# A change to a kernel

A Trainium2 kernel in raw Bass. Each change is traced through the code before it is run; then its result is given, and at the end why.

## The inputs

From the reference program:

~~~python
D_MODEL = 1024
BATCH = 1
SEQ = 512
DEPTH = 1
N_HEADS = 8
HEAD_DIM = 64
ATTN_WIDTH = N_HEADS * HEAD_DIM
IDX_HEADS = 4
IDX_DIM = 64
TOPK_MAX = 256
Q_BLOCK = 128
POOL_WINDOWS = (2, 4, 8, 16)
POOL_GROUPS = 4
POOL_GROUP_DIM = 128
POOL_WIDTH = POOL_GROUPS * POOL_GROUP_DIM
D_FF = 2816
CONV_WIDTH = 3
EPS = 1e-6
N_MOD = 6
IN_SIZES = (ATTN_WIDTH, ATTN_WIDTH, ATTN_WIDTH,
            IDX_HEADS * IDX_DIM, IDX_DIM, IDX_HEADS,
            POOL_WIDTH,
            D_MODEL, D_MODEL)
IN_TOTAL = sum(IN_SIZES)
kernel_name = "hybrid_dsa_pool_convffn_block"
_drawn_inputs = setup_inputs
def setup_inputs(seed: int = 0) -> dict:
    key = jax.random.key(seed)
    ks = jax.random.split(key, 20)
    f = jnp.float32
    D = D_MODEL
    nrm = lambda k, shape, fan: jax.random.normal(k, shape, f) * (fan ** -0.5)
    return {
        "x": jax.random.normal(ks[0], (BATCH, SEQ, D), f),
        "c": jax.random.normal(ks[1], (BATCH, D), f),
        "w_ada": nrm(ks[2], (DEPTH, D, N_MOD * D), D) * 0.5,
        "b_ada": jax.random.normal(ks[3], (DEPTH, N_MOD * D), f) * 0.02,
        "norm1_g": 1.0 + 0.05 * jax.random.normal(ks[4], (DEPTH, D), f),
        "w_in": nrm(ks[5], (DEPTH, D, IN_TOTAL), D),
        "q_norm_g": 1.0 + 0.05 * jax.random.normal(ks[6], (DEPTH, HEAD_DIM), f),
        "k_norm_g": 1.0 + 0.05 * jax.random.normal(ks[7], (DEPTH, HEAD_DIM), f),
        "w_attn_br": nrm(ks[8], (DEPTH, ATTN_WIDTH, D), ATTN_WIDTH),
        "w_pool_grp": nrm(ks[9], (DEPTH, POOL_GROUPS, POOL_GROUP_DIM, POOL_GROUP_DIM), POOL_GROUP_DIM),
        "pool_scale": 1.0 + 0.1 * jax.random.normal(ks[10], (DEPTH, POOL_WIDTH), f),
        "w_pool_br": nrm(ks[11], (DEPTH, POOL_WIDTH, D), POOL_WIDTH),
        "w_out": nrm(ks[12], (DEPTH, D, D), D),
        "norm2_g": 1.0 + 0.05 * jax.random.normal(ks[13], (DEPTH, D), f),
        "w_up": nrm(ks[14], (DEPTH, D, 2 * D_FF), D),
        "conv_w": nrm(ks[15], (DEPTH, CONV_WIDTH, 2 * D_FF), CONV_WIDTH),
        "conv_b": jax.random.normal(ks[16], (DEPTH, 2 * D_FF), f) * 0.02,
        "w_down": nrm(ks[17], (DEPTH, D_FF, D), D_FF),
    }
def setup_inputs(seed=0):
    import zlib
    import numpy as np
    out = dict(_drawn_inputs(seed))
    spreads = {}
    factors = {'norm1_g': 3.005,
     'q_norm_g': 8.0,
     'k_norm_g': 8.0,
     'pool_scale': 3.569,
     'norm2_g': 3.736,
     'conv_b': 8.0}
    for name, (base, spread) in spreads.items():
        noise = np.random.default_rng([zlib.crc32(name.encode()), seed]).standard_normal(out[name].shape)
        drawn = base * np.exp(spread * noise) if base else spread * noise
        out[name] = __import__('jax').numpy.asarray(drawn.astype(out[name].dtype))
    for name, factor in factors.items():
        out[name] = (out[name] * factor).astype(out[name].dtype)
    return out
~~~

## The kernel

This version passes the check below. Parts that the changes do not touch are left out, as marked.

~~~python
from contextlib import ExitStack
import concourse.bass as bass
from concourse import mybir
F32 = mybir.dt.float32
F32R = mybir.dt.float32r
ALU = mybir.AluOpType
ACT = mybir.ActivationFunctionType
AX_X = mybir.AxisListType.X
P = 128
S, D, FF = 512, 1024, 2816
H, HD = 8, 64
IH = 4
# ... lines 13 to 15 left out
NT = S // P
KD = D // P
KA = H * HD // P
# ... lines 19 to 21 left out
WU = KD * P
# ... lines 23 to 30 left out
NSTAGE = 3
# ... lines 32 to 39 left out
SLOTS = STEPS + 5
ORDER = (0, 3, 1, 2)
FILLERS = tuple((kind, m + n) for kind, m in (("gp", 2), ("pb", 0), ("gp", 4), ("pb", 2), ("gp", 6), ("pb", 4),
# ... lines 43 to 48 stand in the diff
    pair, r = divmod(t, 2 * NT)
    return 2 * pair + r % 2, ORDER[r // 2]
def finished(t):
    pair, e = divmod(t - 2 * NT - 3, 2 * NT)
    return (pair, e) if pair >= 0 and e < 2 else None
def filler(t):
    return FILLERS[t // 2], "low" if t % 2 else "high"
# ... lines 56 to 61 left out
class Schedule:
    def __init__(self):
        self.items = []
        self.last_use = []
        self.open = {}
        self.units = []
        self.item_of = []
        self.unit = {}
        self.chunk = {}
# ... lines 71 to 81 stand in the diff
        return len(self.items) - 1
    def split(self, item, part, name=None):
        self.units.append((self.items[item][4] - self.items[item][3], part))
        self.item_of.append(item)
        self.last_use[item] = ("unit", len(self.units))
        if name is not None:
            self.unit[name] = len(self.units) - 1
    def opens(self, name, drain):
# ... lines 90 to 92 left out
        self.before.append(max((k for k in range(n) if self.bank[k] == b), default=None))
        self.bank.append(b)
        self.chunk[name] = n
        self.drains.append(drain)
    def product(self, kind, m):
# ... lines 98 to 103 left out
        w, c0, nk, drain, together = SOURCES[kind]
        if m % together == 0:
            self.open[kind] = self.stage(w, (c0 + m * P,), 0, nk, together)
        self.split(self.open[kind], m % together, (kind, m))
        self.opens((kind, m), drain)
def schedule():
    s = Schedule()
    for kind, n in (("qi", 2), ("kw", 1), ("q", KA), ("u", KA), ("v", KA)):
        for m in range(n):
            s.product(kind, m)
# ... lines 114 to 123 stand in the diff
        if m + 4 < KD:
            s.product("ga", m + 4)
# ... lines 126 to 128 left out
    for m in range(KF):
        item = s.stage("up", (m * P, FF + m * P), 0, KD, 1)
        for part, kind in enumerate(("ua", "ub")):
            s.split(item, part, (kind, m))
            s.opens((kind, m), "dve")
    for m in range(0, KD, 2):
        for k0 in range(0, KF, KD):
            k1 = min(k0 + KD, KF)
            item = s.stage("down", (m * P,), k0, k1, 2)
# ... lines 138 to 142 left out
def build_layer(nc, x, c, w_ada, b_ada, norm1_g, w_in, q_norm_g, k_norm_g, w_attn_br, w_pool_grp, pool_scale,
                w_pool_br, w_out, norm2_g, w_up, conv_w, conv_b, w_down, out):
    sch = schedule()
    drained_count = []
    so_far = {"act": 0, "dve": 0}
    for who in sch.drains:
        so_far[who] += 1
        drained_count.append((who, so_far[who]))
    ada = w_ada[0].rearrange("(k p) n -> p k n", p=P)
# ... lines 152 to 160 left out
    with ExitStack() as ctx:
# ... lines 162 to 172 left out
        stage = place("stage", [P, NSTAGE, 2 * WU], F32)
        ident = place("ident", [P, P], F32)
        ones = place("ones", [P, P], F32)
# ... lines 176 to 178 left out
        csil = place("csil", [P, KD], F32)
        qgain = place("qgain", [P, 1], F32)
        mod = place("mod", [P, 6 * KD], F32)
# ... lines 182 to 197 left out
        def arena(name, shape, dt, kb):
            return place(name, shape, dt, base + int(kb * K1))
# ... lines 200 to 233 left out
        macc = arena("macc", [P, D], F32, 103)
        nrm = arena("nrm", [P, 2, S], F32, 97)
        diag = arena("diag", [P, NT, P], F32, 101)
        merged = arena("merged", [P, 2, KD, S], F32R, 16)
        tga = arena("tga", [P, 4, S], F32, 48)
# ... lines 239 to 244 stand in the diff
        ya = arena("ya", [P, 2, S], F32, 88)
        yb = arena("yb", [P, 2, S], F32, 92)
        ost = arena("ost", [P, 2, NT, P], F32, 96)
# ... lines 248 to 258 stand in the diff
        ada_end_in = sem("ada_end_in")
        stage_in = [sem(f"stage_in{n}") for n in range(NSTAGE)]
# ... lines 261 to 264 left out
        low = sem("low")
        used = sem("used")
# ... lines 267 to 276 left out
        mean_ok = sem("mean_ok")
        root_ok = sem("root_ok")
# ... lines 279 to 285 stand in the diff
        mod_col = sem("mod_col")
        mod_ok = sem("mod_ok")
# ... lines 288 to 342 left out
        class Progress:
            def __init__(self, eng, step):
                self.eng, self.step, self.n, self.last = eng, step, {}, None
            def did(self, ins, signal=None):
                signal = self.step if signal is None else signal
                self.n[id(signal)] = self.n.get(id(signal), 0) + 1
                ins.then_inc(signal, 1)
                self.last = (signal, self.n[id(signal)])
                return self.last
            def settle(self, mark=None):
                signal, n = mark or self.last
                self.eng.wait_ge(signal, n)
        def bank(name):
            return banks[sch.bank[sch.chunk[name]]]
        def await_chunk(eng, name):
            eng.wait_ge(used, sch.unit[name] + 1)
# ... lines 359 to 368 left out
        for n, item in enumerate(sch.items):
            slot_total[n % NSTAGE] += 16 * (len(item[2]) if item[0] == "w" else 1)
            landed.append(slot_total[n % NSTAGE])
        def await_item(eng, n):
            eng.wait_ge(stage_in[n % NSTAGE], landed[n])
        def unit_source(n):
            nk, part = sch.units[n]
            item = sch.item_of[n]
            if item is None:
                return wgrp[:, part:part + 1, :]
            slot = stage[:, item % NSTAGE, :]
            if len(sch.items[item][2]) == 2:
                return slot[:, part * WU:part * WU + nk * P].rearrange("p (k n) -> p k n", n=P)
            wide = sch.items[item][5] * P
            return slot[:, 0:nk * wide].rearrange("p (k n) -> p k n", n=wide)[:, :, part * P:(part + 1) * P]
# ... lines 384 to 387 left out
        @block.sync
        def _(sp):
# ... lines 390 to 403 stand in the diff
                        sp.dma_start(slot[:, part * WU:(part + 1) * WU].rearrange("p (k n) -> p k n", n=P),
                                     weights[w][:, k0:k1, c0:c0 + P]).then_inc(stage_in[n % NSTAGE], 16)
# ... lines 406 to 408 left out
                sp.dma_start(slot[:, 0:(k1 - k0) * wide].rearrange("p (k n) -> p k n", n=wide),
                             weights[w][:, k0:k1, c0:c0 + wide]).then_inc(stage_in[n % NSTAGE], 16)
# ... lines 411 to 421 left out
            sp.dma_start(crow[:, :], c[0].rearrange("(k p) -> k p", p=P)).then_inc(c_in, 16)
            for t in range(NT):
                sp.dma_start(xn[:, t, :], x[0, t * P:(t + 1) * P, :]).then_inc(x_in, 16)
            load_first(0, 0)
            for r, src in ((V_ADA, b_ada), (V_NORM1, norm1_g), (V_NORM2, norm2_g), (V_POOL, pool_scale)):
                v = src[0].rearrange("(k p) -> k p", p=P)
                sp.dma_start(rows[r:r + v.shape[0], 0, :], v).then_inc(rows_in, 16)
            load_first(0, 1)
            for r, src in ((V_Q, q_norm_g), (V_K, k_norm_g)):
                for half in range(2):
                    sp.dma_start(rows[r:r + 1, 0, half * HD:(half + 1) * HD], src).then_inc(rows_in, 16)
            load_first(1, 0)
            taps = conv_w[0].rearrange("j (m p) -> (j m) p", p=P)
            sp.dma_start(rows[:, 1, :], taps[0:P, :]).then_inc(rows_in, 16)
            sp.dma_start(rows[0:TAPS * 2 * KF - P, 2, :], taps[P:TAPS * 2 * KF, :]).then_inc(rows_in, 16)
            sp.dma_start(rows[TAPS * 2 * KF - P:(TAPS + 1) * 2 * KF - P, 2, :],
                         conv_b[0].rearrange("(m p) -> m p", p=P)).then_inc(rows_in, 16)
            sp.dma_start(wgrp[:, :, :], w_pool_grp[0].rearrange("g c d -> c g d")).then_inc(wgrp_in, 16)
            for q in range(1, KD // 2):
# ... lines 441 to 447 stand in the diff
                        load_last(q)
                load_item(n)
            for m in range(KD):
                sp.wait_ge(out_ok, m + 1)
                sp.dma_start(out_v[:, :, m * P:(m + 1) * P], ost[:, m % 2, :, :]).then_inc(stored[m % 2], 16)
            for n in range(2):
                sp.wait_ge(stored[n], 16 * (KD // 2))
        @block.gpsimd
        def _(pool):
# ... lines 457 to 459 left out
            pool.memset(ones[:, :], 1.0).then_inc(consts, 1)
# ... lines 461 to 476 left out
            def low_parts(upto):
                while summed[0] < upto:
                    n = summed[0]
                    pool.wait_ge(high, n + 1)
                    if n >= NRING:
                        pool.wait_ge(used, n - NRING + 1)
                    pool.tensor_tensor(unit_split(n, 1), unit_source(n), unit_split(n, 0).bitcast(F32),
                                       ALU.subtract).then_inc(low, 1)
                    summed[0] += 1
            adds = [0]
            def window_sums(g):
# ... lines 488 to 493 left out
                src, have = u[g % 2], 1
                while have < WINDOWS[g]:
# ... lines 496 to 506 left out
                    src, have = dst, 2 * have
# ... lines 508 to 511 left out
            def k_low(m):
                pool.wait_ge(k_hi, m + 1)
                pool.tensor_tensor(kT[:, 1, m, :], kraw[:, m, :], kT[:, 0, m, :].bitcast(F32),
# ... lines 515 to 537 stand in the diff
            window_sums(1)
            pooled_low(0)
            through(("v", 1))
            window_sums(2)
            through(("v", 2))
            pooled_low(1)
            window_sums(3)
            through(("mg", 1))
            through(("k", 2))
            pooled_low(2)
            through(("k", 3))
            pooled_low(3)
            through(("gp", 1))
            k_low(0)
            k_low(1)
# ... lines 553 to 562 stand in the diff
                if m > 1:
                    pool.wait_ge(x2_add, m - 1)
                pool.tensor_tensor(sqsum[:, :], sqsum[:, :], sq2[:, m % 2, :], ALU.add).then_inc(x2_add, 1)
            low_parts(len(sch.units))
        @block.scalar
        def _(act):
            me = Progress(act, act_step)
            made = [0]
            def high_parts(upto):
                while made[0] < min(upto, len(sch.units)):
# ... lines 573 to 575 left out
                    else:
                        await_item(act, sch.item_of[n])
                    if n >= NRING:
                        act.wait_ge(used, n - NRING + 1)
                        act.wait_ge(low, n - NRING + 1)
# ... lines 581 to 599 left out
            for k in range(KD):
                if k % 2 == 0:
                    act.wait_ge(x_t, k + 1)
                    me.did(act.activation(xT[:, k, :], (SC + PT)[k % 4][:, :], ACT.Copy), x_kept[0])
            act.wait_ge(mean_ok, 1)
            me.did(act.activation(tstat[:, 2, :], tstat[:, 1, :], ACT.Sqrt), root_ok)
            for half in range(2):
                act.wait_ge(mod_first, 1)
# ... lines 608 to 614 stand in the diff
                                          bias=mod[:, shift * KD + k:shift * KD + k + 1]), h_hi)
            h_high(0, 0)
# ... lines 617 to 657 left out
            def k_spread(m):
                src = stat[:, 2, :].rearrange("p (t h) -> p t h", h=2 * H)[:, :, H + 2 * m:H + 2 * m + 2]
# ... lines 660 to 671 left out
            def pooled_high(g):
                act.wait_ge(p_ok, g + 1)
                if g >= 2:
                    act.wait_ge(used, sch.unit["mg", g - 2] + 1)
# ... lines 676 to 727 left out
            def gate(n):
                chunk(("ga", n))
                if n == 0:
                    act.wait_ge(used, sch.unit["pb", KD - 1] + 1)
# ... lines 732 to 734 left out
            for t in range(SLOTS):
# ... lines 736 to 751 left out
                if 3 <= t < STEPS + 3:
# ... lines 753 to 756 left out
                    me.did(act.activation(pT[:, (t - 3) % 2, 0, 0:n], PT[(t - 3) % 2][:, 0:n], ACT.Copy), pt_hi)
                if t and filler(t - 1)[1] == "low":
                    kind, m = filler(t - 1)[0]
                    if kind == "gp":
                        pool_gate(m)
                    if kind == "ga":
                        gate(m)
# ... lines 764 to 777 stand in the diff
                me.did(act.activation(merged[:, 0, m, :], msum[:, m % 2, :], ACT.Copy, scale=0.5), m_hi)
            load_mid(0)
            load_mid(1)
# ... lines 781 to 789 left out
            for m in range(KD):
                chunk(("wo", m))
                await_drained(act, ("wo", m))
                if m == 0:
                    act.wait_ge(m_lo, KD)
# ... lines 795 to 802 stand in the diff
            me.did(act.activation(tstat[:, 2, :], tstat[:, 1, :], ACT.Sqrt), root_ok)
            h_high(1, 3)
            def last_tap(kind, m, y):
                col = m if kind == "ua" else KF + m
                chunk((kind, m))
                me.did(act.activation(y[:, m % 2, :], bank((kind, m))[:, :], ACT.Identity,
# ... lines 809 to 823 left out
            for m in range(0, KD, 2):
                for n in range(sch.unit["dn", m] - 4, sch.unit["dn", m] + 2):
                    act.wait_ge(used, n + 1)
# ... lines 827 to 833 left out
        def _(dve):
# ... lines 835 to 846 left out
            def mod_row_of(j, k):
                q, r = divmod(k, 2)
                if j == 1:
                    if r == 0:
                        dve.wait_ge(ada_in[q][j], 16)
                    elif q == KD // 2 - 1:
# ... lines 853 to 879 stand in the diff
            def mod_vector(j):
                if j == 0:
# ... lines 882 to 889 stand in the diff
                    me.settle()
                    gain = vec[:, V_NORM1:V_NORM1 + KD] if j == 1 else vec[:, V_NORM2:V_NORM2 + KD]
                    me.did(dve.scalar_tensor_tensor(out=gs[:, j // 4, :], in0=mod[:, j * KD:(j + 1) * KD], scalar=1.0,
                                                    in1=gain, op0=ALU.add, op1=ALU.mult))
            def roots(which):
                me.did(dve.tensor_scalar(tstat[:, 1, :], tstat[:, 0, :], 1.0 / D, EPS, ALU.mult, ALU.add), mean_ok)
# ... lines 896 to 918 left out
            for k in range(1, KD, 2):
                dve.wait_ge(x_t, k + 1)
                me.did(copy_of(xT[:, k, :], (SC + PT)[k % 4][:, :]), x_kept[1])
                if k == 3:
                    mod_rows(1, 0)
# ... lines 924 to 926 left out
            for q in range(1, KD // 2):
                mod_rows(1, q)
            mod_vector(1)
# ... lines 930 to 940 stand in the diff
            low_of(kiT[0:HD, 1, :], b[0:HD, :], kiT[0:HD, 0, :], drained["dve"])
            dve.wait_ge(wi_t, 1)
            me.did(dve.tensor_scalar(wi[:, :], OB[:, WC:WC + NT * IH], IH ** -0.5, None, ALU.mult), wi_ok)
            def row_of(tensor, i):
                return tensor[:, offset(i) - P:offset(i + 1) - P]
            def index_sum(n):
                i, h = n // IH + 1, n % IH
                acc = row_of(iscore, i)
# ... lines 949 to 961 left out
            def top_rounds(n):
                for _ in range(n):
                    src = work if rounds[0] else iscore
                    me.settle()
                    found = [me.did(dve.max(top8[:, i, :], row_of(src, i))) for i in range(1, NT)]
                    for i in range(1, NT):
                        me.settle(found[i - 1])
                        me.did(dve.match_replace(out=row_of(work, i), in_to_replace=top8[:, i, :],
                                                 in_values=row_of(src, i), imm_value=TAKEN))
                    rounds[0] += 1
            for n in range(KA):
# ... lines 973 to 975 left out
                me.did(dve.scalar_tensor_tensor(out=qT[:, 1, n, :], in0=bank(("q", n))[:, :], scalar=qgain[:, 0:1],
                                                in1=qT[:, 0, n, :].bitcast(F32), op0=ALU.mult, op1=ALU.subtract),
# ... lines 978 to 983 stand in the diff
                       vS[:, :, 0, 2 * m:2 * m + 2, :], v_lo)
            def mixed(g):
                dve.wait_ge(part_hi, 4 + KA + g + 1)
                me.did(dve.scalar_tensor_tensor(out=mix[:, 1, g, :], in0=bank(("mg", g))[:, :],
                                                scalar=vec[:, V_POOL + g:V_POOL + g + 1],
                                                in1=mix[:, 0, g, :].bitcast(F32),
                                                op0=ALU.mult, op1=ALU.subtract), drained["dve"])
            def pool_mean(g):
                window = WINDOWS[g]
                src, own, mean = wsum[g % 2], u[g % 2], pmean[g % 2]
# ... lines 994 to 999 left out
                me.did(dve.tensor_tensor(mean[:, 0:window - 1], src[:, PAD:PAD + window - 1], invn[:, 0:window - 1],
                                         ALU.mult))
                me.settle()
                me.did(dve.tensor_tensor(mean[:, 0:window - 1], mean[:, 0:window - 1], own[:, PAD:PAD + window - 1],
                                         ALU.subtract), p_ok)
            def k_normed(m):
                dve.wait_ge(kroot_t, m + 1)
                me.did(dve.scalar_tensor_tensor(out=kraw[:, m, :], in0=kraw[:, m, :], scalar=vec[:, V_K:V_K + 1],
# ... lines 1008 to 1015 stand in the diff
            pool_mean(3)
            for m in range(3):
# ... lines 1018 to 1033 left out
            dve.wait_ge(sq_used, 2 * KA)
# ... lines 1035 to 1046 left out
            for t in range(SLOTS):
# ... lines 1048 to 1065 left out
                if 3 <= t < STEPS + 3:
                    n = (step_of(t - 3)[1] + 1) * P
                    slot = (t - 3) % 2
# ... lines 1069 to 1075 left out
                if t and filler(t - 1)[1] == "low" and filler(t - 1)[0][0] == "pb":
                    name = filler(t - 1)[0]
                    m = name[1]
                    await_chunk(dve, name)
                    dve.wait_ge(drained["act"], drained_count[sch.chunk["gp", m]][1])
# ... lines 1081 to 1087 stand in the diff
                                                in1=merged[:, 0, m, :].bitcast(F32), op0=ALU.mult, op1=ALU.subtract),
                       m_lo)
            for m in range(KD):
# ... lines 1091 to 1096 left out
                me.did(dve.scalar_tensor_tensor(out=msum[:, m % 2, :], in0=tga[:, m % 4, :], scalar=1.0,
                                                in1=bank(("ab", m))[:, :], op0=ALU.add, op1=ALU.mult), drained["dve"])
# ... lines 1099 to 1119 stand in the diff
            me.settle()
            roots(1)
            norm(1, 3)
            def first_taps(kind, m, y):
                col = m if kind == "ua" else KF + m
                dve.wait_ge(y_tap, 2 * m + (1 if kind == "ua" else 2))
# ... lines 1126 to 1148 left out
            for m in range(KD):
                await_chunk(dve, ("dn", m))
                me.did(dve.scalar_tensor_tensor(out=xT[:, m, :], in0=bank(("dn", m))[:, :],
                                                scalar=mod[:, 5 * KD + m:5 * KD + m + 1], in1=xT[:, m, :],
                                                op0=ALU.mult, op1=ALU.add), drained["dve"])
        @block.tensor
        def _(pe):
# ... lines 1156 to 1162 left out
            def low_products(n, out_bank, rhs, k0=0, last=True, ks=None):
                nk = sch.units[n][0]
                lo = unit_split(n, 1)
                pe.wait_ge(low, n + 1)
                for k in ks or range(nk):
                    mm = pe.matmul(out_bank[:, :], lo[:, k, :], rhs[:, 0, k0 + k, :], start=False,
                                   stop=last and k == nk - 1)
                    if k == nk - 1:
                        mm.then_inc(used, 1)
# ... lines 1172 to 1175 left out
            def first_products(names, which, lag):
                for name in names:
                    await_bank(pe, name)
                    pe.wait_ge(high, sch.unit[name] + 1)
                for k in range(KD + lag):
# ... lines 1181 to 1186 left out
                    if k >= lag:
                        for name in names:
                            pe.wait_ge(low, sch.unit[name] + 1)
                            mm = pe.matmul(bank(name)[:, :], unit_split(sch.unit[name], 1)[:, k - lag, :],
                                           hT[:, 0, k - lag, :], start=False, stop=k == KD + lag - 1)
                            if k == KD + lag - 1:
                                mm.then_inc(used, 1)
# ... lines 1194 to 1197 left out
            for k in range(KD):
                if k >= 4:
                    pe.wait_ge(x_kept[k % 2], (k - 4) // 2 + 1)
                for t in range(NT):
                    mm = pe.transpose((SC + PT)[k % 4][:, t * P:(t + 1) * P], xn[:, t, k * P:(k + 1) * P],
                                      ident[:, :])
                mm.then_inc(x_t, 1)
            def spread_roots(which):
                pe.wait_ge(diag_ok, NT * (which + 1))
                for t in range(NT):
                    mm = pe.matmul(SC[0][:, t * P:(t + 1) * P], ones[:, :], diag[:, t, :], start=True, stop=True)
                mm.then_inc(root_b, 1)
# ... lines 1210 to 1212 left out
            def row_products(q, rows_q, out_banks):
                for k in (2 * q, 2 * q + 1):
                    for half in range(2):
                        mm = pe.matmul(out_banks[half][0:1, :], csil[:, k:k + 1],
                                       rows_q[:, k % 2, half * S:(half + 1) * S], start=k == 0, stop=k == KD - 1)
                if q == KD // 2 - 1:
                    mm.then_inc(mod_first, 1)
            def row_turn(row, out_bank, n):
                pe.wait_ge(mod_row, 2 * n)
                for k in range(KD):
                    mm = pe.matmul(out_bank[:, k:k + 1], row[:, k * P:(k + 1) * P], ones[0:1, 0:1],
# ... lines 1224 to 1237 stand in the diff
            pe.wait_ge(c_silu, 1)
            pe.wait_ge(ada_in[0][0], 16)
            row_products(0, ada_first[0][0], banks[0:2])
            pe.wait_ge(rows_in, 16 * ROW_LOADS)
            pe.transpose(OB[:, 0:V_END], rows[0:V_END, 0, :], ident[0:V_END, 0:V_END])
            pe.transpose(OB[:, P:2 * P], rows[:, 1, :], ident[:, :])
            left = (TAPS + 1) * 2 * KF - P
            pe.transpose(OB[:, 2 * P:2 * P + left], rows[0:left, 2, :], ident[0:left, 0:left]).then_inc(rows_t, 1)
# ... lines 1246 to 1251 left out
            pe.wait_ge(mod_ok, 2)
            first_products((("qi", 0), ("qi", 1)), 0, 2)
            product(("kw", 0), hT)
            def wi_turn():
                pe.wait_ge(wi_row, 1)
                for t in range(NT):
                    mm = pe.transpose(OB[:, WC + t * IH:WC + (t + 1) * IH], wiT[0:IH, t * P:(t + 1) * P],
                                      ident[0:IH, 0:IH])
                mm.then_inc(wi_t, 1)
            THREE = ((0, 0), (0, 1), (1, 0))
            def index_dots(n):
# ... lines 1263 to 1267 left out
                for a, b in THREE:
                    for e in range(2):
                        r = slice(e * HD, (e + 1) * HD)
                        mm = pe.matmul(SC[e][:, 0:(i + 1) * P], qiT[r, a, h // 2, i * P:(i + 1) * P],
                                       kiT[r, b, 0:(i + 1) * P], start=(a, b) == (0, 0), stop=a == 1)
                        if a == 1:
                            mm.then_inc(i_dot, 1)
            def squares(n):
# ... lines 1276 to 1278 left out
                for t in range(NT):
                    mm = pe.matmul(OB[:, t * 2 * H + 2 * n:t * 2 * H + 2 * n + 2], sq[:, n % 2, t * P:(t + 1) * P],
                                   halves[:, :], start=True, stop=True)
                mm.then_inc(sq_used, 1)
            for n in range(KA):
# ... lines 1284 to 1286 left out
                else:
                    await_bank(pe, ("q", n))
                    high_products(sch.unit["q", n], bank(("q", n)), hT)
                    index_dots(index_steps(n)[0])
                    low_products(sch.unit["q", n], bank(("q", n)), hT)
                    index_dots(index_steps(n)[2])
# ... lines 1293 to 1298 stand in the diff
                    mm = pe.transpose(PT[m % 2][:, t * P:(t + 1) * P], vraw[:, m % 2, t * P:(t + 1) * P], ident[:, :])
                mm.then_inc(v_t, 1)
            def k_turn(m):
# ... lines 1302 to 1304 left out
                for t in range(NT):
                    mm = pe.transpose((SC + PT)[m][:, t * P:(t + 1) * P], kroot[:, m, t * P:(t + 1) * P], ident[:, :])
                mm.then_inc(kroot_t, 1)
            def group(g):
                pe.wait_ge(p_lo, g + 1)
# ... lines 1310 to 1317 stand in the diff
                v_turn(m - 1)
            product(("k", 0), hT)
            v_turn(KA - 1)
            for m in range(1, KA):
                group(m - 1)
                product(("k", m), hT)
                squares(KA + m - 1)
# ... lines 1325 to 1336 left out
            for t in range(SLOTS - 1):
                if t < STEPS and t % 2 == 0:
# ... lines 1339 to 1345 left out
                    for a, b in THREE:
                        for e in range(2):
                            r = slice(e * HD, (e + 1) * HD)
                            mm = pe.matmul(SC[e][:, 0:(i + 1) * P], qT[r, a, h // 2, i * P:(i + 1) * P],
                                           kT[r, b, h // 2, 0:(i + 1) * P], start=(a, b) == (0, 0), stop=a == 1)
                            if a == 1:
                                mm.then_inc(score, 1)
                if 3 <= t < STEPS + 3:
# ... lines 1354 to 1359 left out
                    for j in range(i + 1):
                        mm = pe.transpose(PT[(t - 3) % 2][:, j * P:(j + 1) * P],
                                          prob[:, (t - 3) % 3, j * P:(j + 1) * P], ident[:, :])
                    mm.then_inc(prob_t, 1)
# ... lines 1364 to 1369 left out
                if 4 <= t < STEPS + 4:
                    h, i = step_of(t - 4)
                    pe.wait_ge(pt_lo, t - 3)
                    if t - 4 == 1:
                        who, n = drained_count[max(k for k in range(sch.chunk[FILLERS[0]]) if sch.bank[k] == 2)]
# ... lines 1375 to 1377 left out
                    for j in range(i + 1):
                        for a, b in THREE:
                            mm = pe.matmul(HEADS[h % 2][0:HD, i * P:(i + 1) * P], vS[:, j, a, h, :],
# ... lines 1381 to 1387 stand in the diff
                    product(("ab", n), qT)
                if m + 4 < KD:
                    for n in (m + 4, m + 5):
                        product(("ga", n), hT)
            def token_squares(part):
                if part == 0:
                    pe.wait_ge(x2_add, KD - 2)
                    src = sqsum[:, :]
                else:
                    pe.wait_ge(x2_sq, KD)
                    src = sq2[:, (KD - 1) % 2, :]
                for t in range(NT):
                    mm = pe.matmul(OB[:, part * NT + t:part * NT + t + 1], src[:, t * P:(t + 1) * P], ones[:, 0:1],
                                   start=True, stop=True)
                mm.then_inc(x2_sum, 1)
# ... lines 1403 to 1405 left out
            for ks in (range(KD - 2), range(KD - 2, KD - 1), range(KD - 1, KD)):
                pe.wait_ge(m_lo, ks.stop)
# ... lines 1408 to 1418 stand in the diff
            token_squares(0)
            low_products(sch.unit[final], bank(final), merged)
# ... lines 1421 to 1433 left out
            def out_turn(m):
# ... lines 1435 to 1437 left out
                for t in range(NT):
                    mm = pe.transpose(PT[m % 2][:, t * P:(t + 1) * P], xT[:, m, t * P:(t + 1) * P], ident[:, :])
                mm.then_inc(out_t, 1)
# ... lines 1441 to 1458 left out
def kernel(**inputs):
# ... lines 1460 to 1465 left out
    for name in _INS:
        a = _np.ascontiguousarray(inputs[name])
        arrays[f"in_{name}_dram"] = a
        args.append(nc.dram_tensor(f"in_{name}_dram", a.shape, _mybir.dt.from_np(a.dtype), kind="ExternalInput").ap())
    for i, (shape, dtype) in enumerate(_OUTS):
        dt = _mybir.dt.from_np(_np.dtype(dtype))
        args.append(nc.dram_tensor(f"out_{i}_dram", shape, dt, kind="ExternalOutput").ap())
# ... lines 1473 to 1476 left out
~~~

## The check

Each version is built for the chip and then run in the instruction-level simulator with its race detector on. The run must end, and the outputs must be finite and agree with the reference within bounds. A version can fail by a data race, a semaphore race, a deadlock, NaN or inf, wrong values, a read of memory that it has not written, or a refusal by the build. The simulator fills memory that was never written with NaN and refuses most reads of bytes that still belong to an earlier tile.

## Change 1, to the kernel above

~~~diff
--- before.py
+++ after.py
@@ -43,6 +43,7 @@
                                               ("pb", 6), ("ga", 0), ("ga", 2)) for n in range(2))
 MC, WC = 480, NT * 2 * H
 ROW_LOADS = 11
+ROW_TURN = {1: 0, 3: 1, 4: 2, 2: 3, 5: 4}
 def index_steps(n):
     return range(IH * (n - 1), IH * n) if n else ()
 def step_of(t):
@@ -71,11 +72,6 @@
         self.bank = []
         self.before = []
         self.drains = []
-        self.mods = KD
-    def mod(self, j, q):
-        self.items.append(("mod", j, q))
-        self.mods += 2
-        self.last_use.append(("mod", self.mods))
     def stage(self, w, columns, k0, k1, chunks):
         self.items.append(("w", w, columns, k0, k1, chunks))
         self.last_use.append(None)
@@ -114,10 +110,8 @@
     for name in (("k", 0), ("mg", 0), ("k", 1), ("mg", 1), ("k", 2), ("mg", 2), ("k", 3), ("gp", 0), ("mg", 3),
                  ("gp", 1)):
         s.product(*name)
-    for n, name in enumerate(FILLERS):
+    for name in FILLERS:
         s.product(*name)
-        if n % 4 == 3:
-            s.mod(2, n // 4)
     for m in range(0, KD, 2):
         s.product("ab", m)
         s.product("ab", m + 1)
@@ -239,6 +233,8 @@
         msum = arena("msum", [P, 2, S], F32, 84)
         sq2 = arena("sq2", [P, 2, S], F32, 80)
         sqsum = arena("sqsum", [P, S], F32, 84)
+        ada_early = [arena(f"ada_early{n}", [P, 2, D], F32, (24, 36, 44, 52)[n]) for n in range(KD // 2)]
+        macc_early = [arena(f"macc_early{n}", [P, D], F32, (16, 20)[n]) for n in range(2)]
         ada_mid = [arena(f"ada_mid{n}", [P, 2, D], F32, (88, 56)[n]) for n in range(2)]
         ada_last = [arena(f"ada_last{q}", [P, 2, D], F32, (20, 28, 36, 72)[q]) for q in range(KD // 2)]
         guT = arena("guT", [P, 2, KF, S], F32R, 0)
@@ -248,11 +244,14 @@
         banks = [ctx.enter_context(nc.psum_tensor(f"bank{n}", [P, S], F32)) for n in range(8)]
         SC, PT, OB = banks[3:5], banks[5:7], banks[7]
         HEADS = (OB, banks[2])
+        def column_bank(j):
+            return {1: OB, 4: PT[1]}.get(j, PT[0])
         def sem(name):
             return ctx.enter_context(nc.semaphore(name))
         rows_in = sem("rows_in")
         x_in = sem("x_in")
         wgrp_in = sem("wgrp_in")
+        ada_early_in = [sem(f"ada_early_in{q}") for q in range(KD // 2)]
         ada_mid_in = [sem(f"ada_mid_in{n}") for n in range(2)]
         ada_last_in = [sem(f"ada_last_in{q}") for q in range(KD // 2)]
         ada_in = [[sem(f"ada_in{q}_{j}") for j in range(2)] for q in range(KD // 2)]
@@ -279,7 +278,6 @@
         diag_ok = sem("diag_ok")
         root_b = sem("root_b")
         mod_sum = sem("mod_sum")
-        mod_term = sem("mod_term")
         mod_first = sem("mod_first")
         mod_row = sem("mod_row")
         mod_turn = sem("mod_turn")
@@ -390,14 +388,8 @@
             def load_item(n):
                 item = sch.items[n]
                 if n >= NSTAGE:
-                    kind, count = sch.last_use[n - NSTAGE]
-                    sp.wait_ge({"mod": mod_sum, "unit": low}[kind], count)
+                    sp.wait_ge(low, sch.last_use[n - NSTAGE][1])
                 slot = stage[:, n % NSTAGE, :]
-                if item[0] == "mod":
-                    _, j, q = item
-                    sp.dma_start(slot.rearrange("p (k n) -> p k n", k=2), ada[:, 2 * q:2 * q + 2, j * D:(j + 1) * D]
-                                 ).then_inc(stage_in[n % NSTAGE], 16)
-                    return
                 _, w, columns, k0, k1, chunks = item
                 if len(columns) == 2:
                     for part, c0 in enumerate(columns):
@@ -441,7 +433,19 @@
                 for j in range(2):
                     if (q, j) != (1, 0):
                         load_first(q, j)
+            def load_early(j, q):
+                sp.wait_ge(mod_sum, KD if j == 3 else KD * ROW_TURN[3] + 2 * q + 2)
+                if j == 3 and q == 0:
+                    sp.wait_ge(mod_first, 1)
+                sp.dma_start(ada_early[q][:, :, :], ada[:, 2 * q:2 * q + 2, j * D:(j + 1) * D]
+                             ).then_inc(ada_early_in[q], 16)
             for n, item in enumerate(sch.items):
+                if n == NSTAGE:
+                    for q in range(KD // 2):
+                        load_early(3, q)
+                if n in (NSTAGE + 3, NSTAGE + 4):
+                    for q in (2 * (n - NSTAGE - 3), 2 * (n - NSTAGE - 3) + 1):
+                        load_early(4, q)
                 if item[:3] == ("w", "up", (3 * P, FF + 3 * P)):
                     sp.wait_ge(used, sch.unit["wo", KD - 1] + 1)
                     for q in range(KD // 2):
@@ -515,23 +519,6 @@
                                    ALU.subtract).then_inc(k_lo, 1)
             def through(name):
                 low_parts(sch.unit[name] + 1)
-            def mod_rows(j, q):
-                item = sch.items.index(("mod", j, q))
-                await_item(pool, item)
-                if q == 0:
-                    pool.wait_ge(used, sch.unit["mg", KA - 2] + 1)
-                    pool.wait_ge(mod_col, j - 1)
-                for r in range(2):
-                    k = 2 * q + r
-                    row = stage[:, item % NSTAGE, r * D:(r + 1) * D]
-                    c_k = csil[:, k:k + 1].to_broadcast([P, D])
-                    pool.wait_ge(mod_sum, KD * (j - 1) + k)
-                    if k == 0:
-                        pool.tensor_tensor(macc[:, :], row, c_k, ALU.mult).then_inc(mod_sum, 1)
-                    else:
-                        pool.tensor_tensor(row, row, c_k, ALU.mult).then_inc(mod_term, 1)
-                        pool.wait_ge(mod_term, k)
-                        pool.tensor_tensor(macc[:, :], macc[:, :], row, ALU.add).then_inc(mod_sum, 1)
             through(("u", 3))
             window_sums(0)
             through(("v", 0))
@@ -553,10 +540,6 @@
             through(("gp", 2))
             k_low(2)
             k_low(3)
-            for n, name in enumerate(FILLERS):
-                through(name)
-                if n % 4 == 3:
-                    mod_rows(2, n // 4)
             for m in range(1, KD - 1):
                 low_parts(min(sch.unit["wo", m] + 3, sch.unit["wo", KD - 1] + 1))
                 pool.wait_ge(x2_sq, m + 1)
@@ -608,7 +591,7 @@
                 me.did(act.activation(mrow[:, half * S:(half + 1) * S], banks[half][0:1, :], ACT.Copy), mod_row)
             high_parts(NRING)
             def h_high(which, shift):
-                act.wait_ge(mod_ok, shift + (2 if shift == 0 else 1))
+                act.wait_ge(mod_ok, 2 if shift == 0 else 3)
                 for k in range(KD):
                     act.wait_ge(n_ok, which * KD + k + 1)
                     me.did(act.activation(hT[:, 0, k, :], nrm[:, k % 2, :], ACT.Identity,
@@ -764,14 +747,13 @@
                     if kind == "pb":
                         chunk((kind, m))
             def load_mid(n):
-                j, q = divmod(n, KD // 2)
                 if n == 0:
                     act.wait_ge(exp_ok, STEPS)
                 if n == 1:
                     act.wait_ge(used, sch.unit["pb", KD - 1] + 1)
                 if n >= 2:
-                    act.wait_ge(mod_sum, 2 * KD + 2 * (n - 1))
-                act.dma_start(ada_mid[n % 2][:, :, :], ada[:, 2 * q:2 * q + 2, (3 + j) * D:(4 + j) * D]
+                    act.wait_ge(mod_sum, KD * ROW_TURN[2] + 2 * (n - 1))
+                act.dma_start(ada_mid[n % 2][:, :, :], ada[:, 2 * n:2 * n + 2, 2 * D:3 * D]
                               ).then_inc(ada_mid_in[n % 2], 16)
             def merged_high(m):
                 act.wait_ge(m_ok, m + 1)
@@ -795,8 +777,6 @@
                 if m >= 3:
                     act.wait_ge(x2_add, m - 2)
                 me.did(act.activation(sqsum[:, :] if m == 0 else sq2[:, m % 2, :], xT[:, m, :], ACT.Square), x2_sq)
-                if m < 4:
-                    load_mid(m + 4)
                 if m == KD - 2:
                     me.did(act.activation(tstat[:, 2, 0:1], ones[:, 0:1], ACT.Sqrt))
             act.wait_ge(mean_ok, 2)
@@ -853,27 +833,28 @@
                         dve.wait_ge(ada_end_in, 16)
                     row = ada_first[q][j][:, r, :]
                 elif j in (3, 4):
-                    n = (j - 3) * (KD // 2) + q
                     if r == 0:
-                        dve.wait_ge(ada_mid_in[n % 2], 16 * (n // 2 + 1))
-                    row = ada_mid[n % 2][:, r, :]
-                elif j == 5:
+                        dve.wait_ge(ada_early_in[q], 16 * (j - 2))
+                    row = ada_early[q][:, r, :]
+                elif j == 2:
+                    if r == 0:
+                        dve.wait_ge(ada_mid_in[q % 2], 16 * (q // 2 + 1))
+                    row = ada_mid[q % 2][:, r, :]
+                else:
                     if r == 0:
                         dve.wait_ge(ada_last_in[q], 16)
                     row = ada_last[q][:, r, :]
+                acc = macc_early[j - 3] if j in (3, 4) else macc
+                if k == 0:
+                    if j == 2:
+                        dve.wait_ge(used, sch.unit["mg", KA - 2] + 1)
+                    if j == 5:
+                        dve.wait_ge(mod_col, ROW_TURN[2] + 1)
+                    me.did(dve.tensor_scalar(acc[:, :], row, csil[:, 0:1], None, ALU.mult), mod_sum)
                 else:
-                    item = sch.items.index(("mod", j, q))
-                    if r == 0:
-                        await_item(dve, item)
-                    row = stage[:, item % NSTAGE, r * D:(r + 1) * D]
-                if k == 0:
-                    if j > 1:
-                        dve.wait_ge(mod_col, j - 1)
-                    me.did(dve.tensor_scalar(macc[:, :], row, csil[:, 0:1], None, ALU.mult), mod_sum)
-                else:
-                    dve.wait_ge(mod_sum, KD * (j - 1) + k)
-                    me.did(dve.scalar_tensor_tensor(out=macc[:, :], in0=row, scalar=csil[:, k:k + 1],
-                                                    in1=macc[:, :], op0=ALU.mult, op1=ALU.add), mod_sum)
+                    dve.wait_ge(mod_sum, KD * ROW_TURN[j] + k)
+                    me.did(dve.scalar_tensor_tensor(out=acc[:, :], in0=row, scalar=csil[:, k:k + 1],
+                                                    in1=acc[:, :], op0=ALU.mult, op1=ALU.add), mod_sum)
             def mod_rows(j, q):
                 mod_row_of(j, 2 * q)
                 mod_row_of(j, 2 * q + 1)
@@ -882,8 +863,8 @@
                     dve.wait_ge(mod_turn, 1)
                     src = banks[2][:, 0:KD]
                 else:
-                    dve.wait_ge(mod_col, j)
-                    src = (OB if j == 1 else PT[0])[:, MC:MC + KD]
+                    dve.wait_ge(mod_col, ROW_TURN[j] + 1)
+                    src = column_bank(j)[:, MC:MC + KD]
                 me.did(dve.tensor_tensor(mod[:, j * KD:(j + 1) * KD], src,
                                          vec[:, V_ADA + j * KD:V_ADA + (j + 1) * KD], ALU.add), mod_ok)
                 if j in (1, 4):
@@ -930,11 +911,15 @@
             mod_vector(0)
             dve.wait_ge(x_kept[0], KD // 2)
             norm(0, 0)
+            mod_rows(3, 0)
+            mod_rows(3, 1)
             def low_of(out_ap, full, hi, signal):
                 me.did(dve.tensor_tensor(out_ap, full, hi.bitcast(F32), ALU.subtract), signal)
             for m in range(2):
                 dve.wait_ge(part_hi, m + 1)
                 low_of(qiT[:, 1, m, :], bank(("qi", m))[:, :], qiT[:, 0, m, :], drained["dve"])
+            mod_rows(3, 2)
+            mod_rows(3, 3)
             dve.wait_ge(part_hi, 4)
             b = bank(("kw", 0))
             me.did(dve.tensor_tensor(kiT[HD:P, 1, :], b[0:HD, :], kiT[0:HD, 0, :].bitcast(F32), ALU.subtract))
@@ -978,6 +963,7 @@
                        drained["dve"])
                 for k in index_steps(n)[3:]:
                     index_sum(k)
+                mod_rows(4, n)
             def v_low(m):
                 dve.wait_ge(v_hi, m + 1)
                 low_of(vS[:, :, 1, 2 * m:2 * m + 2, :], PT[m % 2][:, :].rearrange("p (t h d) -> p t h d", t=NT, h=2),
@@ -1008,8 +994,10 @@
                                                 in1=(SC + PT)[m][:, :], op0=ALU.mult, op1=ALU.mult), kn_ok)
             top_rounds(4)
             pool_mean(0)
+            mod_vector(3)
             top_rounds(2)
             pool_mean(1)
+            mod_vector(4)
             top_rounds(2)
             pool_mean(2)
             top_rounds(2)
@@ -1081,7 +1069,6 @@
                     me.did(dve.scalar_tensor_tensor(out=ypool[:, m, :], in0=ypool[:, m, :], scalar=1.0,
                                                     in1=bank(name)[:, :], op0=ALU.add, op1=ALU.mult),
                            drained["dve"])
-            mod_vector(2)
             def merged_low(m):
                 dve.wait_ge(m_hi, m + 1)
                 me.did(dve.scalar_tensor_tensor(out=merged[:, 1, m, :], in0=msum[:, m % 2, :], scalar=0.5,
@@ -1099,21 +1086,17 @@
                 me.settle()
                 me.did(dve.tensor_tensor(msum[:, m % 2, :], msum[:, m % 2, :], ypool[:, m, :], ALU.add), m_ok)
                 if m in (1, 3):
-                    mod_rows(3, m // 2)
+                    mod_rows(2, m // 2)
             merged_low(KD - 1)
-            mod_rows(3, 2)
+            mod_rows(2, 2)
+            mod_rows(2, 3)
+            mod_vector(2)
+            me.settle()
             for m in range(KD):
                 await_chunk(dve, ("wo", m))
                 me.did(dve.scalar_tensor_tensor(out=xT[:, m, :], in0=bank(("wo", m))[:, :],
                                                 scalar=mod[:, 2 * KD + m:2 * KD + m + 1], in1=xT[:, m, :],
                                                 op0=ALU.mult, op1=ALU.add), drained["dve"])
-                if m == 0:
-                    mod_rows(3, 3)
-                if m == 2:
-                    mod_vector(3)
-                if 2 <= m < 2 + KD // 2:
-                    mod_rows(4, m - 2)
-            mod_vector(4)
             dve.wait_ge(x2_sum, 2)
             me.did(dve.tensor_reduce(tstat[:, 0, :], OB[:, 0:2 * NT].rearrange("p (m t) -> p t m", t=NT), AX_X,
                                      ALU.add))
@@ -1224,14 +1207,14 @@
                                    start=True, stop=True)
                 mm.then_inc(mod_turn, 1)
             def mod_columns(j):
-                pe.wait_ge(mod_sum, KD * j)
-                out_bank = OB if j == 1 else PT[0]
+                pe.wait_ge(mod_sum, KD * (ROW_TURN[j] + 1))
                 if j == 1:
                     pe.wait_ge(vecs, 1)
-                else:
-                    pe.wait_ge(mod_ok, j)
+                if j == 5:
+                    pe.wait_ge(mod_ok, ROW_TURN[2] + 2)
+                acc = macc_early[j - 3] if j in (3, 4) else macc
                 for k in range(KD):
-                    mm = pe.matmul(out_bank[:, MC + k:MC + k + 1], macc[:, k * P:(k + 1) * P], ones[:, 0:1],
+                    mm = pe.matmul(column_bank(j)[:, MC + k:MC + k + 1], acc[:, k * P:(k + 1) * P], ones[:, 0:1],
                                    start=True, stop=True)
                 mm.then_inc(mod_col, 1)
             pe.wait_ge(x_kept[0], KD // 2)
@@ -1293,6 +1276,8 @@
                     squares(n - 1)
             def v_turn(m):
                 pe.wait_ge(drained["act"], drained_count[sch.chunk["v", m]][1])
+                if m < 2:
+                    pe.wait_ge(mod_ok, ROW_TURN[3 + m] + 2)
                 if m >= 2:
                     pe.wait_ge(v_lo, m - 1)
                 for t in range(NT):
@@ -1310,8 +1295,11 @@
                 product(("mg", g), pooled[g % 2][:, :, :].rearrange("p a (k n) -> p a k n", k=1))
             product(("u", 0), hT)
             squares(KA - 1)
+            mod_columns(3)
             for g in range(1, KA):
                 product(("u", g), hT)
+                if g == 1:
+                    mod_columns(4)
             product(("v", 0), hT)
             for m in range(1, KA):
                 product(("v", m), hT)
@@ -1381,7 +1369,6 @@
                                            pT[:, t % 2, b, j * P:(j + 1) * P],
                                            start=j == 0 and (a, b) == (0, 0), stop=j == i and a == 1)
                     mm.then_inc(pv_ok, 1)
-            mod_columns(2)
             pe.wait_ge(head_lo, H)
             for m in range(0, KD, 2):
                 for n in (m, m + 1):
@@ -1408,11 +1395,9 @@
                 for name in firsts:
                     high_products(sch.unit[name], bank(name), merged, ks=ks)
                     low_products(sch.unit[name], bank(name), merged, ks=ks)
+            mod_columns(2)
             for m in range(2, KD - 1):
                 product(("wo", m), merged)
-                if m == 2:
-                    mod_columns(3)
-            mod_columns(4)
             final = ("wo", KD - 1)
             await_bank(pe, final)
             high_products(sch.unit[final], bank(final), merged)
~~~

### Trace

1. Diff in order.
 - ROW_TURN = {1:0, 3:1, 4:2, 2:3, 5:4}.
 - "mod" items leave Schedule and the stage ring.
 - New SBUF: ada_early at 24, 36, 44, 52 KiB (8 KiB each); macc_early at 16 and 20 (4 KiB each).
 - column_bank: OB for 1, PT[1] for 4, else PT[0]. Semaphores ada_early_in added, mod_term removed.
 - SP: load_item waits only on low; load_early at items 3, 6, 7.
 - Pool: mod_rows and the filler loop go.
 - ACT: h_high threshold 3; load_mid now serves row 2, and calls 4 to 7 go.
 - DVE: mod_row_of sources and thresholds; mod_rows(3), (4), (2) and mod_vector(3), (4), (2) move.
 - PE: mod_columns moves; v_turn(0) and v_turn(1) wait on mod_ok.

2. Does mod_sum still count correctly? DVE traces rows 1, 3, 4, 2, 5, eight increments each: 8, 16, 24, 32, 40. For k > 0 the wait is `KD * ROW_TURN[j] + k`: row 3 k=1 waits 9, row 4 k=7 waits 23, row 2 k=1 waits 25, row 5 k=7 waits 39. Each is the preceding accumulation. mod_columns waits 16 for 3, 24 for 4, 32 for 2, 40 for 5. With Pool's rows gone, every increment comes from one in-order engine. Counts agree.

3. Does mod_ok match? Vectors 0 and 1 give 2, vector 3 gives 3, vector 4 gives 4, vector 2 gives 5. h_high(1, 3) needs shift row 3 and waits 3. v_turn(0) waits 1+2 = 3, v_turn(1) waits 2+2 = 4. mod_columns(5) waits 3+2 = 5. mod_col reaches 1, 2, 3, 4, 5, and mod_vector waits `ROW_TURN[j] + 1`. All match.

4. ada_early reuse. Row 3 loads wait mod_sum 8 and, at q=0, mod_first, so both readers of the first row buffers are finished (DVE for row 1, PE for row 0); the later q follow on the same queue. Row 4 loads wait 8+2q+2 = 10, 12, 14, 16, which is after both row-3 reads of that buffer. DVE waits `16 * (j - 2)`: 16, then 32. The second DMA is issued only after DVE has passed 16, so two DMAs never mix on one semaphore. The Trainium skill's DMA page says only the full 16 means landed, and full multiples are what is awaited.

5. Can SP and DVE block each other? Items 0 to 2 load without a low wait, then load_early(3, q) needs only the first rows and mod_first. DVE reaches mod_rows(3, 0) after norm(0, 0), with nothing of item 3 needed. For row 4, a slot holds 2*WU, so at most two chunks: qi is item 0, kw 1, q 2 and 3, u 4 and 5, v 6 and 7, if the left-out together values are two. load_early(4, 0..1) follows load_item(5), which waits low for q1 (count 5). load_early(4, 2..3) follows load_item(6), which waits low for q3 (count 7). DVE needs the latter only in iteration n=2, after q2 has been drained. Low of q3 needs used to be 7 minus NRING; with a ring of even 2, that is q1 finished, which precedes q2 on PE. No circle.

6. Does PE deadlock in the u and v phase? mod_columns(3) follows u0 and waits 16, reached before DVE's q loop. mod_columns(4) follows u1 and waits 24, the end of iteration n=3, whose index dots PE has issued before u0. v_turn(0), after v1, waits mod_vector(3). On DVE that lies behind top_rounds(4) and pool_mean(0), which needs window_sums(0) and low of u3. Low of v0 and window_sums(1) serve pool_mean(1) ahead of mod_vector(4); v_turn(1) follows v2. None needs a v transpose. The wait closes.

7. PSUM. PT[0] and PT[1] last held x transposes. PE waits x_kept[0] for the ScalarE reads; DVE's PT[1] copies precede its row 4 sums, so mod_sum 24 covers them. After mod_columns(3), the next printed writer of PT[0] is v_turn(0), held by mod_ok 3 until the DVE read is finished. PT[1] and v_turn(1) pair the same way with 4. Later mod_columns(2) writes PT[0] after all probability transposes, whose readers PE awaited by pt_lo and head_lo; wo products ran beside row columns in bank PT[0] in the old order too, where an unguarded chunk there would have clashed. Columns 480 to 487 lie within one bank, and each is a single start and stop matmul.

8. The wo phase. DVE does mod_rows(2, 0) at m=1 and (2, 1) at m=3, from ada_mid 0 and 1 at count 16. load_mid(2) waits 24+2 = 26 and load_mid(3) waits 28, which free those buffers. q=2, 3 await 32. The calls for n=2 and 3 are in left-out lines; removed calls are exactly 4 to 7. mod_vector(2) then waits mod_col 4, issued by PE after the firsts. Could the firsts need wo0 drained? Their ks loop ends every name together, so high and low of all of them were already needed before wo0's used increment. PE waits 32, which DVE reaches before it waits on mod_col. No cycle, and `me.settle()` covers mod before wo reads it.

9. Neighbours. mod_vector(3) is followed by top_rounds, which settles. mod_vector(4) settles before gs, and the next top_rounds settles gs. macc: row 2 k=0 comes after mod_vector(1) awaited mod_col 1 and waits used for mg 2; row 5 waits mod_col 4, the read of row 2. Pool's low_parts in the wo loop starts at wo1+3 and sweeps all filler units in order, so removing the filler loop loses no unit.

10. SBUF overlaps. Merged (16 to 48) and tga (48 to 56) overlap the early rows but are written in the gate and merge phase, far behind mod_ok 4 through PE. Arena occupants in left-out lines 200 to 233 at 16 to 32 and 36 to 60 KiB cannot be checked; the uneven offsets skip 32 to 36. No new ScalarE or Pool wait guards an occupant that might start during the q and u phases.

11. Weighing: all counts, bank handovers and wait chains close. The riskiest new access is the PT[0]/PT[1] column result beside v_turn, closed by `pe.wait_ge(mod_ok, ROW_TURN[3 + m] + 2)`. The residue is a possible race with an unprinted arena tenant. The forecast is a pass.

Verdict before the run: it passes the check (chance of passing: 73 in 100).

### Result

The version passed the check. It also gave the right result on a Trainium2 chip.

## Why change 1 passed

A near version failed with a data race:

~~~text
RaceCondition: Single-core race (core 0)
READ(mod_59) without proper synchronization with prior op WRITE(mod_59) which is DVE instruction #462, but this READ is only synchronized with DVE instructions through #461.
Prior Instruction I-3036 : DVE TensorTensor wait:S[mod_col]>=4 out=[dt.float32@mod_59_set+16:[[48, 128], [1, 8]]] in=[dt.float32@bank5_set+480:[[512, 128], [1, 8]], dt.float32@vec_55_set+16:[[70, 128], [1, 8]]] op=AluOpType.add  update:S[mod_ok]++1
[cut]
~~~

From that version to this one:

~~~diff
--- before.py
+++ after.py
@@ -435,5 +435,5 @@
                         load_first(q, j)
             def load_early(j, q):
-                sp.wait_ge(mod_sum, KD * ROW_TURN[j - 2 if j == 3 else 3] + (KD if j == 3 else 2 * q + 2))
+                sp.wait_ge(mod_sum, KD if j == 3 else KD * ROW_TURN[3] + 2 * q + 2)
                 if j == 3 and q == 0:
                     sp.wait_ge(mod_first, 1)
@@ -1092,4 +1092,5 @@
             mod_rows(2, 3)
             mod_vector(2)
+            me.settle()
             for m in range(KD):
                 await_chunk(dve, ("wo", m))
~~~

The easiest place to break is the new neighbour pair on the Vector queue before the `wo` loop. `mod_vector(2)` now runs directly before the loop, whose first instruction takes `scalar=mod[:, 2 * KD + m:2 * KD + m + 1]`. In the old order the vector was formed before the merge, with several settles between.

`await_chunk(dve, ("wo", m))` waits on `used`, a PE count. It does not show that the Vector write of `mod` has completed. `me.settle()` does: the last mark is `mod_ok`, and rows 1, 0, 3, 4, 2 make it 5.

The near version lacks that line. Its message names the write: a TensorTensor waiting `mod_col` >= 4, reading `bank5` at column 480 and writing `mod` at 16 to 23, which is row 2. The unordered read of `mod` is likely the `wo` multiply at m = 0, since the message does not print the reader.

The deciding rule is in the message and on the Vector engine page of the Trainium skill: queue order does not make a same-engine read-after-write safe, and a per-partition scalar written by the preceding instruction was measured stale. The near version on a chip is not run.

Two other risks close on printed lines: `mod_sum` runs 8, 16, 24, 32, 40, and `v_turn` waits `mod_ok` 3 and 4.

The trace in hindsight. The forecast was right. Step 8 decided it: `me.settle()` covers `mod` before `wo` reads it, which is exactly what the near version lacked. Recounted: `mod_col` 4 and `mod_ok` 5 for row 2, `load_mid` waits 26 and 28, row 4 loads 10 to 16.

Step 11 ranked the PT banks as riskiest; the near run points at the `mod` read instead. Step 5 assumed NRING of 2 and the chunk widths, and step 8 the unprinted calls of `load_mid(2)` and `load_mid(3)`. Step 10 left open the arena tenants under the early buffers; the pass settles these for the simulator, and the chip gave the right result.

To carry over. When a Vector instruction that produces a per-partition scalar is moved next to its consumer, check for a wait that covers that producer's completion or an explicit drain; a wait on another engine's count does not supply it when that engine has not waited for the producer, directly or through another engine.
